# Hybrid transformer layer: mLSTM and attention mixer, routed experts, embedding gate

A Trainium2 kernel in raw Bass, and a series of changes to it. Each change is traced through the code, then its result is given.

Each engine runs its own program inside one block, and counting semaphores alone order them. Projection, attention and mLSTM stages come first, with weight chunks passing through a six-slot `ring` whose reuse is gated by `chunk_done`. The expert stage loops over `npass` passes and `PAIRS` expert pairs: the tensor engine gathers tokens into `aux`, accumulates gate-up sums with their bias in `hu`, transposes the activations and accumulates the down product in `po`. The vector engine builds `sel`, `onehot` and `ghot`, applies the clamped gate, and adds each scattered result to `xt` one pair late; the scalar engine evacuates `aux` and `po`. A final gate product, a sigmoid and the earlier projection `pple` complete the output.

## The inputs

The reference program's inputs, by name, type and shape:

~~~text
x: float32 [1, 256, 1024]
p: float32 [1, 1, 256, 256]
mix_norm_g: float32 [1, 1024]
w_in: float32 [1, 1024, 3600]
conv_w: float32 [1, 4, 1024]
conv_b: float32 [1, 1024]
igate_b: float32 [1, 8]
fgate_b: float32 [1, 8]
mlstm_head_g: float32 [1, 8, 64]
q_norm_g: float32 [1, 64]
k_norm_g: float32 [1, 64]
w_out: float32 [1, 1024, 1024]
ffn_norm_g: float32 [1, 1024]
w_router: float32 [1, 1024, 32]
b_router: float32 [1, 32]
w_gate_up: float32 [1, 32, 1024, 2048]
b_gate_up: float32 [1, 32, 2048]
w_down: float32 [1, 32, 1024, 1024]
b_down: float32 [1, 32, 1024]
ple_norm_g: float32 [1, 1024]
w_ple_gate: float32 [1, 1024, 1024]
w_ple_proj: float32 [1, 256, 1024]
~~~

## The kernel

This version passes the check below. Parts that the changes do not touch are left out, as marked.

~~~python
from contextlib import ExitStack
import concourse.bass as bass
from concourse import mybir
F32 = mybir.dt.float32
I32 = mybir.dt.int32
U32 = mybir.dt.uint32
ALU = mybir.AluOpType
ACT = mybir.ActivationFunctionType
AX = mybir.AxisListType
P = 128
EPS = 1e-6
LIMIT = 7.0
ALPHA = 1.702
TOP_K = 4
MASKED = -1.0e30
RING = 6
SLOTS = 64
def hybrid_layer(nc, x, p, mix_norm_g, w_in, conv_w, conv_b, igate_b, fgate_b, mlstm_head_g, q_norm_g,
                 k_norm_g, w_out, ffn_norm_g, w_router, b_router, w_gate_up, b_gate_up, w_down, b_down,
                 ple_norm_g, w_ple_gate, w_ple_proj, out):
    S, D = x.shape[1:]
    H, DH = mlstm_head_g.shape[1:]
    E = w_router.shape[2]
    PLE = p.shape[3]
    K = D // P
    TT = S // P
    W = H * DH
    CONV = conv_w.shape[1]
    PAIRS = E // 2
    NB = 512
    HALVES = D // NB
    IG = 4 * W
    MB = IG + 2 * H
    SECTIONS = [MB, MB + W, MB + 2 * W, 0, W, 2 * W, 3 * W]
    CHUNK_QK, CHUNK_WO_B, CHUNK_PLE, CHUNK_WO_A = 3, 7, 8, 9
    J_NORM, J_VB, J_QK, J_V, J_O, J_WO_B, J_PLE, J_WO_A = 0, 4, 6, 14, 16, 18, 22, 26
    JOB_CHUNK = [0, 0, 1, 1, 2, 2, 3, 3, 3, 3, 4, 4, 4, 4, 5, 5, 6, 6] + [7] * 4 + [8] * 4 + [9] * 8
    JOBS = len(JOB_CHUNK)
    MOE0 = 10
    LATE = 16 * 10
    GATE_STEPS = 10
    POST = 7
    CONSTS = 16
    PER_PAIR = K + K // 2
    TRI = P + S
    ROWS = 10
    QUADS = TT * HALVES
# ... lines 48 to 50 left out
    with ctx:
        def sb(name, shape, dt=F32):
            return ctx.enter_context(nc.sbuf_tensor(name, shape, dt))
        def sem(name):
            return ctx.enter_context(nc.semaphore(name))
        hu = ctx.enter_context(nc.psum_tensor("hu", [P, 4, NB], F32))
        po = ctx.enter_context(nc.psum_tensor("po", [P, 2, NB], F32))
        aux = ctx.enter_context(nc.psum_tensor("aux", [P, 2, NB], F32))
# ... lines 59 to 109 left out
        VX = TT * H * (DH + 1)
# ... lines 111 to 250 left out
        def slot(n, width, parts):
            return ring[:, n % RING, 0:parts * width].rearrange("p (k n) -> p k n", n=width)
        def wait_chunk(eng, n):
            eng.wait_ge(ring_full[n % RING], 16 * (n // RING + 1))
        def last_of_chunk(j):
            return j + 1 == JOBS or JOB_CHUNK[j + 1] != JOB_CHUNK[j]
        def done_job(j, ins):
            ins.then_inc(chunk_done if last_of_chunk(j) else job_ps, 1)
        def wait_job(eng, j):
            if last_of_chunk(j):
                eng.wait_ge(chunk_done, JOB_CHUNK[j] + 1)
            else:
                eng.wait_ge(job_ps, sum(not last_of_chunk(i) for i in range(j + 1)))
        QUAD_BANKS = [hu[:, 2, :], hu[:, 3, :], po[:, 0, :], po[:, 1, :]]
        def quad(buf, q):
            return buf[:, q // HALVES, (q % HALVES) * NB:(q % HALVES + 1) * NB]
        block = ctx.enter_context(nc.Block())
        @block.sync
        def _(sp):
            for tt in range(TT):
                sp.dma_start(xt[:, tt, :], x_src[:, tt, :]).then_inc(x_loaded[tt], 16)
            def load(n, dst, src):
                if n >= RING:
                    sp.wait_ge(chunk_done, n - RING + 1)
                sp.dma_start(dst, src).then_inc(ring_full[n % RING], 16)
            sp.wait_ge(zero_ready, 1)
            sp.dma_start(rows[0:1, :], mix_norm_g).then_inc(rows_loaded, 16)
            sp.dma_start(rows[1:2, :], ple_norm_g).then_inc(rows_loaded, 16)
# ... lines 279 to 284 left out
            load(0, slot(0, NB, K), w_in_k[:, :, SECTIONS[0]:SECTIONS[0] + NB])
            sp.wait_ge(zero_ready, 2)
            sp.dma_start(w_if[:, :, 0:2 * H], w_in_k[:, :, IG:IG + 2 * H]).then_inc(small_loaded, 16)
            sp.dma_start(ig_bias[:], igate_b.rearrange("o h -> h o")).then_inc(small_loaded, 16)
# ... lines 289 to 299 left out
            for j in range(4):
                sp.dma_start(bias[32 * j:32 * j + E, 0, :], b_gate_up[0][:, j * NB:(j + 1) * NB]).then_inc(late_loaded, 16)
            for j in range(HALVES):
                sp.dma_start(bias[32 * j:32 * j + E, 1, :], b_down[0][:, j * NB:(j + 1) * NB]).then_inc(late_loaded, 16)
            load(CHUNK_PLE, slot(CHUNK_PLE, D, PLE // P), w_pp_k)
            load(CHUNK_WO_A, slot(CHUNK_WO_A, D, 4), w_out_k[:, 0:4, :])
            def load_pair(it, pair):
                for c in range(PER_PAIR):
                    s = (MOE0 + c) % RING
                    sp.wait_ge(chunk_done, it * PER_PAIR + (MOE0 + c - RING + 1))
                    if c < K:
                        sp.dma_start(ring[:, s, :].rearrange("p (e n) -> p e n", e=2),
                                     gu_src[c, :, bass.ds(pair * 2, 2), :]).then_inc(ring_full[s], 16)
                    else:
                        j = c - K
                        sp.dma_start(ring[:, s, :].rearrange("p (e n) -> p e n", e=2),
                                     dn_src[j, :, bass.ds(pair * 2, 2), :]).then_inc(ring_full[s], 16)
# ... lines 317 to 324 left out
            for c in range(2):
                s = (MOE0 + c) % RING
                sp.wait_ge(chunk_done, npass * (PER_PAIR * PAIRS) + (MOE0 + c - RING + 1))
                sp.dma_start(slot(MOE0 + c, D, 4), w_pg_k[:, 4 * c:4 * c + 4, :]).then_inc(ring_full[s], 16)
            for q in range(QUADS):
                sp.wait_ge(fin_step, 2 * q + 2)
                sp.dma_start(quad(out_dst, q), quad(xs, q)).then_inc(stored, 16)
            sp.wait_ge(stored, 16 * TT * HALVES)
        @block.gpsimd
        def _(pool):
            g = nc.gpsimd
            g.memset(rows, 0.0).then_inc(zero_ready, 1)
            g.memset(w_if, 0.0).then_inc(zero_ready, 1)
            g.memset(ident[:], 0.0).then_inc(zero_ready, 1)
            g.memset(sel_gate[:], 0.0).then_inc(zero_ready, 1)
            pool.wait_ge(zero_ready, 4)
            g.affine_select(out=ident[:], in_=ident[:], compare_op=ALU.not_equal, fill=1.0, base=0,
                            pattern=[[-1, P]], channel_multiplier=1).then_inc(const_ready, 1)
# ... lines 343 to 349 left out
            g.memset(zrow[:], 0.0).then_inc(const_ready, 1)
            g.memset(tri[:], 1.0).then_inc(zero_ready, 1)
            g.memset(before[:], 1.0).then_inc(zero_ready, 1)
            g.memset(sel_head[:], 0.0).then_inc(zero_ready, 1)
            g.iota(dist[:, 0:P], pattern=[[1, P]], base=0, channel_multiplier=-1,
                   allow_small_or_imprecise_dtypes=True).then_inc(zero_ready, 1)
            g.iota(dist[:, P:TRI], pattern=[[1, S]], base=-P, channel_multiplier=-1,
                   allow_small_or_imprecise_dtypes=True).then_inc(zero_ready, 1)
            pool.wait_ge(zero_ready, 9)
            g.affine_select(out=dist[:, 0:P], in_=dist[:, 0:P], compare_op=ALU.is_ge, fill=MASKED, base=0,
                            pattern=[[-1, P]], channel_multiplier=1).then_inc(const_ready, 1)
# ... lines 361 to 374 left out
            def mask_decay(h):
                pool.wait_ge(dmat_ready, h + 1)
                d = dmat[:, h % 2, :].rearrange("p (b s) -> p b s", b=3)[:, 0:3:2, :]
                g.tensor_tensor(d, d, tri[:].rearrange("p (o s) -> p o s", o=1).to_broadcast([P, 2, P]),
                                ALU.mult).then_inc(dmask_ready, 1)
            def head_squares(grp):
                pool.wait_ge(post_step, POST * grp + 4)
                c = grp * S
                g.tensor_tensor(hm[:, :, W + c:W + c + S], hm[:, :, c:c + S], hm[:, :, c:c + S], ALU.mult)\
                 .then_inc(post_sq, 1)
            for h in range(4):
                mask_decay(h)
            pool.wait_ge(late_loaded, LATE)
            for tt in range(TT):
                pool.wait_ge(og_ready, tt + 1)
                g.tensor_tensor(og[:, tt, :], og[:, tt, :], g_head[:], ALU.mult).then_inc(ogg_ready, 1)
            for h in range(4, 7):
                mask_decay(h)
            head_squares(0)
            mask_decay(7)
            head_squares(1)
            pool.wait_ge(wr_loaded, 16)
            pool.wait_ge(cols_ready, 1)
            g.tensor_tensor(w_r[:], w_r[:], cols[:, :, 9:10].to_broadcast([P, K, E]), ALU.mult).then_inc(wr_ready, 1)
            pool.wait_ge(x2_ready, 12)
            g.memset(ghotT, 0.0).then_inc(ghotT_ready, 1)
            g.memset(out_s, 0.0).then_inc(out_s_ready, HALVES)
            g.memset(sel_expert[:], 0.0).then_inc(zero_ready, 1)
            pool.wait_ge(zero_ready, 10)
            for j in range(4):
                v = sel_expert[32 * j:32 * j + 32]
                g.affine_select(out=v, in_=v, compare_op=ALU.not_equal, fill=1.0, base=0,
                                pattern=[[-1, E], [0, SLOTS]], channel_multiplier=1).then_inc(sel_built, 1)
        @block.tensor
        def _(pe):
            mm = nc.tensor.matmul
            tr = nc.tensor.transpose
            def evacuated(j):
                if j < J_VB:
                    pe.wait_ge(normed_ready, j - J_NORM + 1)
                elif j < J_QK:
                    pe.wait_ge(vb_ready, j - J_VB + 1)
                elif j < J_V:
# ... lines 418 to 426 left out
                else:
                    pe.wait_ge(x2_ready, QUADS + j - J_WO_A + 1)
            def job(j):
                n = JOB_CHUNK[j]
# ... lines 431 to 489 left out
            def norm_transposes(i):
                pe.wait_ge(normed_ready, i + 1)
                if i >= 2:
                    pe.wait_ge(bqT_ready, i - 1)
                elif i == 0:
                    pe.wait_ge(gate_step, GATE_STEPS)
                for j in range(4):
                    last = tr(aux[:, i % 2, j * P:(j + 1) * P], normed[:, i % 2, j * P:(j + 1) * P], ident[:])
                last.then_inc(normT_ps, 1)
# ... lines 499 to 507 left out
            def head_rows(h):
                return slice(DH * (h % 2), DH * (h % 2) + DH)
            def moba_scores(h):
                if h == 0:
                    pe.wait_ge(bqT_ready, 4)
                if h >= 2:
                    pe.wait_ge(bias_ready, h - 1)
                r = head_rows(h)
                q, k = bqT[r, h // 2, :], bqT[r, 4 + h // 2, :]
                mm(po[:, h % 2, 0:P], q[:, 0:P], k[:, 0:P], start=True, stop=True)
                mm(po[:, h % 2, P:TRI], q[:, P:S], k, start=True, stop=True).then_inc(bscore_ps, 1)
            def moba_transposes(h):
                pe.wait_ge(pn_ready, 2 * h + 2)
                if h == 0:
                    pe.wait_ge(acol_ready, 1)
                    pe.wait_ge(emc_ready, 1)
                if h >= 2:
                    pe.wait_ge(pnT_ready, h - 1)
                for b in range(3):
                    last = tr((aux[:, 0, :] if h % 2 else hu[:, 2, :])[:, b * P:(b + 1) * P],
                              smat[:, h % 2, b * P:(b + 1) * P], ident[:])
                last.then_inc(pnT_ps, 1)
            def moba_values(h):
                pe.wait_ge(pnT_ready, h + 1)
                if h == 0:
                    pe.wait_ge(vb_ready, TT)
                if h % 2 == 0 and h >= 4:
                    pe.wait_ge(bo_ready, h // 2 - 1)
                r = head_rows(h)
                v = vb[:, :, h * DH:(h + 1) * DH]
                bank = aux[:, 1, :] if h // 2 % 2 else hu[:, 3, :]
                mm(bank[r, 0:S], v[:, 0, :], dmat[:, h % 2, 0:S], start=True, stop=False)
                mm(bank[r, P:S], v[:, 1, :], dmat[:, h % 2, S:TRI], start=False, stop=True).then_inc(bo_ps, 1)
            moba_scores(0)
            moba_scores(1)
# ... lines 543 to 549 left out
            def mlstm_scores(h):
                pe.wait_ge(qk_ready, K)
                if h == 0:
                    pe.wait_ge(const_ready, CONSTS)
                    pe.wait_ge(pnT_ready, H)
                if h >= 2:
                    pe.wait_ge(smat_ready, h - 1)
                mm((aux[:, 0, :] if h % 2 else hu[:, 2, :])[:, 0:S], sel_head[:, h, :], negm[:], start=True, stop=True)
                r = head_rows(h)
                q, k = qkT[r, h // 2, :], qkT[r, 4 + h // 2, :]
                mm(po[:, h % 2, 0:S], k[:, 0:P], q, start=True, stop=True)
                mm(po[:, h % 2, S:TRI], k[:, P:S], q[:, P:S], start=True, stop=True).then_inc(mscore_ps, 1)
            def mlstm_num(h):
                pe.wait_ge(smat_ready, h + 1)
# ... lines 564 to 572 left out
                mm(bank[:, n:2 * n], s[:, P:S], vx[:, 0, h, :], start=True, stop=False)
                mm(bank[:, n:2 * n], s[:, S:TRI], vx[:, 1, h, :], start=False, stop=True).then_inc(num_ps, 1)
            def output_transposes(grp):
                pe.wait_ge(hm_ready, grp + 1)
                bank = aux[:, 0, :] if grp else hu[:, 2, :]
                for j in range(2):
                    for tt in range(TT):
                        c = grp * S + j * P
                        last = tr(bank[:, j * S + tt * P:j * S + (tt + 1) * P], hm[:, tt, c:c + P], ident[:])
                last.then_inc(hmT_ps, 1)
# ... lines 583 to 595 left out
            for k in range(PLE // P):
                for tt in range(TT):
                    last = tr(hu[:, 1, k * S + tt * P:k * S + tt * P + P], pt_in[:, tt, k * P:(k + 1) * P], ident[:])
            last.then_inc(pT_ps, 1)
            mlstm_num(6)
            pe.wait_ge(pT_ready, 1)
            job(J_PLE)
            mlstm_num(7)
# ... lines 604 to 612 left out
            def quad_transposes(q):
                for j in range(4):
                    last = tr(QUAD_BANKS[q][:, j * P:(j + 1) * P], quad(xt, q)[:, j * P:(j + 1) * P], ident[:])
                last.then_inc(xq_ps, 1)
            def logits(tt):
                pe.wait_ge(xq_ready, HALVES * (tt + 1))
                for k in range(K):
                    last = mm(aux[:, tt, 0:E], hT[:, k, tt * P:(tt + 1) * P], w_r[:, k, :], start=(k == 0), stop=(k == K - 1))
                last.then_inc(logit_ps, 1)
            job(J_WO_A + 4)
            job(J_WO_A + 5)
            for q in range(2):
                pe.wait_ge(x2_ready, 2 * QUADS + q + 1)
                quad_transposes(q)
            job(J_WO_A + 6)
# ... lines 628 to 630 left out
            for q in range(2, 4):
                pe.wait_ge(x2_ready, 2 * QUADS + q + 1)
                quad_transposes(q)
            logits(1)
# ... lines 635 to 639 left out
            mm(hu[:, 0, 2 * E:3 * E], ones[:], mask[:, 0, :], start=True, stop=False)
            mm(hu[:, 0, 2 * E:3 * E], ones[:], mask[:, 1, :], start=False, stop=True).then_inc(pos_ps, 1)
            def gather():
                for k in range(K):
                    for tt in range(TT):
                        last = mm(aux[:, k // 4, (k % 4) * P:(k % 4 + 1) * P], h2[:, tt, k * P:(k + 1) * P],
                                  onehot[:, tt, :, :].rearrange("p e s -> p (e s)"), start=(tt == 0), stop=(tt == TT - 1))
                    if k % 4 == 3:
                        last.then_inc(xg_ps, 1)
            def scatter(tt):
                for n in range(HALVES):
                    last = mm(po[:, n, :], ghotT[:, tt * P:(tt + 1) * P], out_s[:, n * NB:(n + 1) * NB],
                              start=True, stop=True)
                last.then_inc(scatter_ps, 1)
            pe.wait_ge(onehot_ready, 1)
            pe.wait_ge(xs_ready, 2 * TT)
            gather()
            pe.wait_ge(npass_ready, 1)
            npass = pe.value_load(npass_i[0:1, 0:1], min_val=1, max_val=S // SLOTS)
            with pe.Fori(0, npass) as ps:
                with pe.Fori(0, PAIRS) as pair:
                    it = ps * PAIRS + pair
                    for k in range(K):
                        if k == 0:
                            pe.wait_ge(xg_ready, it * 2 + 2)
                        if k == 1:
                            pe.wait_ge(sel_ready, it + 1)
                            for j in range(4):
                                mm(hu[:, j, :], sel[32 * j:32 * j + E, :], bias[32 * j:32 * j + E, 0, :], start=False,
                                   stop=False, skip_group_check=True)
                        if k == 2:
                            pe.wait_ge(out_s_ready, it * 2 + 2)
                            pe.wait_ge(ghotT_ready, it + 1)
                            scatter(0)
                        if k == 4:
                            pe.wait_ge(y_done, it * QUADS + 2)
                            scatter(1)
                        if k == 5:
                            pe.wait_ge(ghot_ready, it + 1)
                            for tt in range(TT):
                                last = tr(aux[:, 0, tt * P:(tt + 1) * P], ghot[:, tt, :, :].rearrange("p e s -> p (e s)"),
                                          ident[:])
                            last.then_inc(ghotT_ps, 1)
                        s = (MOE0 + k) % RING
                        pe.wait_ge(ring_full[s], it * 32 + 16 * ((MOE0 + k) // RING + 1))
                        for j in range(4):
                            for e in range(2):
                                last = mm(hu[e * SLOTS:(e + 1) * SLOTS, j, :], xg[:, k, e * SLOTS:(e + 1) * SLOTS],
                                          ring[:, s, e * 2048 + j * NB:e * 2048 + (j + 1) * NB],
                                          start=(k == 0), stop=(k == K - 1), skip_group_check=True)
                        last.then_inc(chunk_done, 1)
                    pe.wait_ge(onehot_ready, it + 2)
                    pe.wait_ge(ghotT_ready, it + 2)
                    gather()
                    for c in range(2):
                        pe.wait_ge(xg_ready, it * 2 + (3 + c))
                        pe.wait_ge(act_ready, it * 2 + (c + 1))
                        for b in range(4):
                            c0 = (2 * c + b // 2) * 2 * P + b % 2
                            last = tr(aux[:, c, b * P:(b + 1) * P], act_s[:, c0:c0 - b % 2 + 2 * P:2], ident[:])
                        last.then_inc(actT_ps, 1)
                    pe.wait_ge(y_done, it * QUADS + QUADS)
                    for n in range(HALVES):
                        mm(po[:, n, :], sel[32 * n:32 * n + E, :], bias[32 * n:32 * n + E, 1, :], start=True, stop=False,
                           skip_group_check=True)
                    for j in range(K // 2):
                        c = K + j
                        s = (MOE0 + c) % RING
                        if j % 2 == 0:
                            pe.wait_ge(actT_ready, it * 2 + (j // 2 + 1))
                        pe.wait_ge(ring_full[s], it * 32 + 16 * ((MOE0 + c) // RING + 1))
                        for f in range(2):
                            for n in range(HALVES):
                                for e in range(2):
                                    o = (e * 2 + f) * D + n * NB
                                    last = mm(po[e * SLOTS:(e + 1) * SLOTS, n, :],
                                              actT[:, 2 * j + f, e * SLOTS:(e + 1) * SLOTS], ring[:, s, o:o + NB],
                                              start=False, stop=(j == K // 2 - 1 and f == 1),
                                              skip_group_check=True)
                        last.then_inc(chunk_done, 1)
            pe.wait_ge(out_s_ready, npass * (2 * PAIRS) + 2)
            pe.wait_ge(ghotT_ready, npass * PAIRS + 1)
            for tt in range(TT):
                pe.wait_ge(y_done, npass * (PAIRS * QUADS) + 2 * tt)
                scatter(tt)
            pe.wait_ge(y_done, npass * (PAIRS * QUADS) + QUADS)
            for q in range(QUADS):
                quad_transposes(q)
            for tt in range(TT):
                pe.wait_ge(hT_act, 8 + 4 * tt)
                pe.wait_ge(hT_dve, 8 + 4 * tt)
                for n in range(HALVES):
                    for k in range(K):
                        if tt == 0 and n == 0 and k % 4 == 0:
                            c = k // 4
                            pe.wait_ge(ring_full[(MOE0 + c) % RING], npass * (PAIRS * 32) + 16 * ((MOE0 + c) // RING + 1))
                        last = mm(hu[:, (tt * 2 + n) % 2, :] if tt == 0 else aux[:, n, :], hT[:, k, tt * P:(tt + 1) * P],
                                  slot(MOE0 + k // 4, D, 4)[:, k % 4, n * NB:(n + 1) * NB],
# ... lines 738 to 740 left out
        def _(dve):
            v = nc.vector
            def rstd(i):
                dve.wait_ge(root_ready, i + 1)
                v.reciprocal(stat[:, 16 + i:17 + i], stat[:, 8 + i:9 + i]).then_inc(rstd_ready, 1)
                dve.wait_ge(rstd_ready, i + 1)
                return stat[:, 16 + i:17 + i]
# ... lines 748 to 750 left out
            dve.wait_ge(cols_ps, 1)
            v.tensor_copy(cols[:].rearrange("p k r -> p (k r)"), aux[:, 0, 0:K * ROWS]).then_inc(cols_ready, 1)
            dve.wait_ge(cols_ready, 1)
            for k in range(4, K):
# ... lines 755 to 757 left out
            dve.wait_ge(gpart_ps, 1)
            v.tensor_copy(gpart, aux[:, 1, 0:S]).then_inc(gpart_ready, 1)
            def normed_half(i):
                ss = small[:, 0:H]
# ... lines 762 to 772 left out
            def normed_transposed(i):
                dve.wait_ge(normT_ps, i + 1)
                j, tt = 4 * (i // 2), i % 2
                v.tensor_scalar(bqT[:, j:j + 4, tt * P:(tt + 1) * P],
                                aux[:, i % 2, :].rearrange("p (j t) -> p j t", j=4),
                                cols[:, 0, 7 + i // 2:8 + i // 2], DH ** -0.5 if i < 2 else 1.0,
                                ALU.mult, ALU.mult).then_inc(bqT_ready, 1)
# ... lines 780 to 783 left out
            def gate(ins):
                n[0] += 1
                ins.then_inc(gate_step, 1)
                dve.wait_ge(gate_step, n[0])
# ... lines 788 to 808 left out
            def moba_max(h):
                dve.wait_ge(bscore_ps, h + 1)
                slope = 2.0 ** (-8.0 * (h + 1) / H)
                b = expo[:, h % 2, :]
                v.scalar_tensor_tensor(out=b, in0=dist[:], scalar=slope, in1=po[:, h % 2, 0:TRI],
                                       op0=ALU.mult, op1=ALU.add).then_inc(bias_ready, 1)
                dve.wait_ge(bias_ready, h + 1)
                v.tensor_reduce(negmax[:, h % 2, 0:1], b[:, 0:P], AX.X, ALU.max, negate=True).then_inc(bmax_ready, 1)
                v.tensor_reduce(negmax[:, h % 2, 1:2], b[:, P:TRI], AX.X, ALU.max, negate=True).then_inc(bmax_ready, 1)
# ... lines 818 to 839 left out
            def residual(j):
                wait_job(dve, j)
                i = j - J_WO_B if j < J_PLE else QUADS + j - J_WO_A
                if i >= QUADS:
                    dve.wait_ge(x2_ready, i - QUADS + 1)
                x_q = quad(xt, i % QUADS)
                v.tensor_tensor(x_q, x_q, hu[:, j % 2, :], ALU.add).then_inc(x2_ready, 1)
            post = [0]
            def step(ins):
                post[0] += 1
                ins.then_inc(post_step, 1)
                dve.wait_ge(post_step, post[0])
            def mlstm_output(grp):
                heads = slice(4 * grp, 4 * grp + 4)
                def st(c):
                    return small[:, 64 + 8 * c:72 + 8 * c].rearrange("p (t h) -> p t h", t=TT)
                def wide(c):
                    return st(c).rearrange("p t (h o) -> p t h o", o=1).to_broadcast([P, TT, 4, DH])
# ... lines 858 to 876 left out
            def routed(ins, wait=True):
                steps[0] += 1
                ins.then_inc(route, 1)
                if wait:
                    dve.wait_ge(route, steps[0])
            def route_tile(tt):
                dve.wait_ge(ss_ready, TT + HALVES * (tt + 1))
                c = 24 + 2 * tt
                v.tensor_tensor(stat[:, 2 + tt:3 + tt], stat[:, c:c + 1], stat[:, c + 1:c + 2], ALU.add).then_inc(sum_ready, 1)
# ... lines 886 to 928 left out
            def one_hot(first):
                v.tensor_tensor(onehot, iota_s[:].rearrange("p (a b s) -> p a b s", a=1, b=1).to_broadcast([P, TT, 2, SLOTS]),
                                posm[:, :, first].rearrange("p t (e o) -> p t e o", o=1).to_broadcast([P, TT, 2, SLOTS]),
                                ALU.is_equal).then_inc(onehot_ready, 1)
# ... lines 933 to 941 left out
            routed(v.reciprocal(stat[:, 36:38], stat[:, 34:36]))
            for tt in range(TT):
                v.tensor_scalar(gates[:, tt, :], gates[:, tt, :], stat[:, 36 + tt:37 + tt], None, ALU.mult)\
                 .then_inc(gates_ready, 1)
            dve.wait_ge(gates_ready, TT)
            def add_y(tt):
                for n in range(HALVES):
                    q = tt * HALVES + n
                    v.tensor_tensor(quad(xt, q), quad(xt, q), po[:, n, :], ALU.add).then_inc(y_done, 1)
            dve.wait_ge(sel_built, 4)
            dve.wait_ge(npass_ready, 1)
            npass = dve.value_load(npass_i[0:1, 0:1], min_val=1, max_val=S // SLOTS)
            with dve.Fori(0, npass) as ps:
                with dve.Fori(0, PAIRS) as pair:
                    it = ps * PAIRS + pair
                    dve.wait_ge(chunk_done, it * PER_PAIR + MOE0)
                    v.tensor_copy(sel.rearrange("p (e s) -> p e s", e=2), sel_expert[:, bass.ds(pair * 2, 2), :])\
                     .then_inc(sel_ready, 1)
                    dve.wait_ge(onehot_ready, it + 1)
                    gp = gates[:, :, bass.ds(pair * 2, 2)]
                    v.tensor_tensor(ghot, onehot, gp.rearrange("p t (e o) -> p t e o", o=1)
                                    .to_broadcast([P, TT, 2, SLOTS]), ALU.mult).then_inc(ghot_ready, 1)
                    dve.wait_ge(ghot_ready, it + 1)
                    dve.wait_ge(xg_ps, it * 2 + 2)
                    one_hot(bass.ds(pair * 2 + 2, 2))
                    for tt in range(TT):
                        dve.wait_ge(scatter_ps, it * TT + (tt + 1))
                        add_y(tt)
                    dve.wait_ge(y_done, it * QUADS + QUADS)
                    dve.wait_ge(chunk_done, it * PER_PAIR + (MOE0 + K))
                    for c in range(2):
                        v.tensor_scalar(glu[:, c * NB:(c + 1) * NB], hu[:, c, :], LIMIT, None, ALU.min)\
                         .then_inc(glu_ready, 1)
                    for c in range(2):
                        v.tensor_scalar(lin[:, c * NB:(c + 1) * NB], hu[:, 2 + c, :], LIMIT, -LIMIT, ALU.min, ALU.max)\
                         .then_inc(lin_ready, 1)
                    dve.wait_ge(lin_ready, it * 2 + 2)
                    for c in range(2):
                        q = slice(c * NB, (c + 1) * NB)
                        dve.wait_ge(sig_ready, it * 2 + (c + 1))
                        v.tensor_tensor(glu[:, q], glu[:, q], sig[:, q], ALU.mult).then_inc(gated_ready, 1)
                        dve.wait_ge(gated_ready, it * 2 + (c + 1))
                        v.scalar_tensor_tensor(out=act_s[:, q], in0=lin[:, q], scalar=1.0, in1=glu[:, q],
                                               op0=ALU.add, op1=ALU.mult).then_inc(act_ready, 1)
                dve.wait_ge(onehot_ready, ps * PAIRS + (PAIRS + 1))
                v.tensor_scalar(posm[:], posm[:], -float(SLOTS), None, ALU.add).then_inc(posm_step, 1)
                dve.wait_ge(posm_step, ps + 1)
            for tt in range(TT):
                dve.wait_ge(scatter_ps, npass * (PAIRS * TT) + (tt + 1))
                add_y(tt)
            def quad_columns(q):
                dve.wait_ge(xq_ps, QUADS + q + 1)
                for j in range(4):
                    k = 4 * (q % HALVES) + j
                    v.tensor_scalar(hT[:, k, q // HALVES * P:(q // HALVES + 1) * P], QUAD_BANKS[q][:, j * P:(j + 1) * P],
                                    cols[:, k, 1:2], None, ALU.mult).then_inc(hT_dve, 1)
            for tt in range(TT):
                quad_columns(2 * tt + 1)
            for tt in range(TT):
                dve.wait_ge(ss_ready, 3 * TT + HALVES * (tt + 1))
                c = 28 + 2 * tt
                v.tensor_tensor(stat[:, 4 + tt:5 + tt], stat[:, c:c + 1], stat[:, c + 1:c + 2], ALU.add).then_inc(sum_ready, 1)
                rstd(2 * TT + tt)
            for q in range(QUADS):
                dve.wait_ge(fin_sig, q + 1)
                v.tensor_tensor(quad(xs, q), quad(lin2, q), quad(pple, q), ALU.mult).then_inc(fin_step, 1)
                dve.wait_ge(fin_step, 2 * q + 1)
                v.tensor_tensor(quad(xs, q), quad(xs, q), quad(xt, q), ALU.add).then_inc(fin_step, 1)
        @block.scalar
        def _(act):
            a = nc.scalar
            def root(i, src, wait):
                if wait:
                    act.wait_ge(sum_ready, i - 1)
                a.activation(stat[:, 8 + i:9 + i], src, ACT.Sqrt, scale=1.0 / D, bias=eps_t[:]).then_inc(root_ready, 1)
            act.wait_ge(const_ready, 2)
            for tt in range(TT):
# ... lines 1019 to 1027 left out
            for i in range(4):
# ... lines 1029 to 1032 left out
                act.wait_ge(nstat, 2 * i + 1)
                a.activation(small[:, 2 * H:3 * H], small[:, 0:H], ACT.Sqrt, scale=1.0 / DH, bias=eps_t[:]).then_inc(nroot, 1)
                if i == 0:
                    act.wait_ge(gate_step, 3)
                    a.activation(fln, fneg, ACT.Exp).then_inc(gate_act, 1)
                    act.wait_ge(gate_act, 1)
                    a.activation(fln, fln, ACT.Ln, bias=1.0).then_inc(gate_act, 1)
            act.wait_ge(gcol_ps, 1)
            a.activation(emc[:].rearrange("p t h -> p (t h)"), hu[:, 3, 0:TT * H], ACT.Exp).then_inc(emc_ready, 1)
            for tt in range(TT):
                wait_job(act, J_VB + tt)
                a.copy(vb[:, tt, :], hu[:, tt, :]).then_inc(vb_ready, 1)
            def moba_exp(h):
                act.wait_ge(bmax_ready, 2 * h + 2)
                if h >= 2:
                    act.wait_ge(pnT_ps, h - 1)
                for tt, (lo, hi) in enumerate(((0, P), (P, TRI))):
                    a.activation(smat[:, h % 2, lo:hi], expo[:, h % 2, lo:hi], ACT.Exp, bias=negmax[:, h % 2, tt:tt + 1],
                                 accum_out=psum_[:, h % 2, tt:tt + 1]).then_inc(prob_ready, 1)
            def moba_pair(i):
                act.wait_ge(bo_ps, 2 * i + 2)
                a.copy(mixT[:, 4 + i, :], (aux[:, 1, :] if i % 2 else hu[:, 3, :])[:, 0:S]).then_inc(bo_ready, 1)
            moba_exp(0)
            moba_exp(1)
            for h in range(H):
                act.wait_ge(pnT_ps, h + 1)
                if h >= 2:
                    act.wait_ge(bo_ps, h - 1)
                a.copy(dmat[:, h % 2, :], (aux[:, 0, :] if h % 2 else hu[:, 2, :])[:, 0:TRI]).then_inc(pnT_ready, 1)
                if h + 2 < H:
                    moba_exp(h + 2)
# ... lines 1064 to 1069 left out
            def v_tile(tt):
                wait_job(act, J_V + tt)
                a.copy(vx[:, tt, :, 0:DH], hu[:, tt, :].rearrange("p (h d) -> p h d", h=H)).then_inc(v_ready, 1)
            def decay(h):
                act.wait_ge(expo_ready, 2 * h + 2)
                if h == 0:
                    act.wait_ge(bo_ps, H)
                a.activation(dmat[:, h % 2, :], expo[:, h % 2, :], ACT.Exp).then_inc(dmat_ready, 1)
            def numerator(h):
                act.wait_ge(num_ps, h + 1)
                a.copy(num[:, :, h, :], (aux[:, 1, :] if h % 2 else hu[:, 3, :])[:, 0:2 * (DH + 1)]
                       .rearrange("p (t d) -> p t d", t=TT)).then_inc(num_ready, 1)
            def ple_tile(q):
                wait_job(act, J_PLE + q)
                a.copy(quad(pple, q), hu[:, (J_PLE + q) % 2, :]).then_inc(pple_ready, 1)
            def head_roots(grp):
                act.wait_ge(post_step, POST * grp + 5)
                a.activation(small[:, 88:96], small[:, 80:88], ACT.Sqrt, scale=1.0 / DH, bias=eps_t[:]).then_inc(post_act, 1)
            def output_tile(grp):
                act.wait_ge(hmT_ps, grp + 1)
                a.copy(mixT[:, 2 * grp:2 * grp + 2, :].rearrange("p k s -> p (k s)"),
                       aux[:, 0, :] if grp else hu[:, 2, :]).then_inc(hmT_ready, 1)
            v_tile(0)
            moba_pair(3)
# ... lines 1094 to 1096 left out
            for h in range(6):
                if h < TT:
                    wait_job(act, J_O + h)
                    a.activation(og[:, h, :], hu[:, h, :], ACT.Sigmoid).then_inc(og_ready, 1)
                numerator(h)
                decay(h + 2)
                if h == 4:
                    head_roots(0)
            act.wait_ge(pT_ps, 1)
            a.copy(pT.rearrange("p k s -> p (k s)"), hu[:, 1, :]).then_inc(pT_ready, 1)
            numerator(6)
            ple_tile(0)
# ... lines 1109 to 1115 left out
            def quad_squares(q, col):
                a.activation(quad(junk, q), quad(xt, q), ACT.Square, accum_out=stat[:, col:col + 1]).then_inc(ss_ready, 1)
            for q in range(QUADS):
                act.wait_ge(x2_ready, 2 * QUADS + q + 1)
                quad_squares(q, 24 + q)
                if q % 2 == 1:
                    root(TT + q // 2, stat[:, 2 + q // 2:3 + q // 2], True)
                act.wait_ge(xq_ps, q + 1)
                tt, n = divmod(q, HALVES)
                a.copy(hT[:, 4 * n:4 * n + 4, tt * P:(tt + 1) * P], QUAD_BANKS[q].rearrange("p (j t) -> p j t", j=4))\
                 .then_inc(xq_ready, 1)
            for tt in range(TT):
                act.wait_ge(negtop_ready, tt + 1)
                a.activation(gates[:, tt, :], lg[:, tt, :], ACT.Exp, bias=stat[:, 32 + tt:33 + tt]).then_inc(route_exp, 1)
            def gathered(count):
                for c in range(2):
                    act.wait_ge(xg_ps, count + (c + 1))
                    a.copy(xg[:, 4 * c:4 * c + 4, :].rearrange("p k s -> p (k s)"), aux[:, c, :]).then_inc(xg_ready, 1)
            gathered(0)
            act.wait_ge(npass_ready, 1)
            npass = act.value_load(npass_i[0:1, 0:1], min_val=1, max_val=S // SLOTS)
            with act.Fori(0, npass) as ps:
                with act.Fori(0, PAIRS) as pair:
                    it = ps * PAIRS + pair
                    act.wait_ge(ghotT_ps, it + 1)
                    a.copy(ghotT, aux[:, 0, 0:S]).then_inc(ghotT_ready, 1)
                    for c in range(2):
                        act.wait_ge(glu_ready, it * 2 + (c + 1))
                        a.activation(sig[:, c * NB:(c + 1) * NB], glu[:, c * NB:(c + 1) * NB], ACT.Sigmoid,
                                     scale=ALPHA).then_inc(sig_ready, 1)
                    gathered(it * 2 + 2)
                    for c in range(2):
                        act.wait_ge(actT_ps, it * 2 + (c + 1))
                        a.copy(actT[:, 4 * c:4 * c + 4, :].rearrange("p k s -> p (k s)"), aux[:, c, :])\
                         .then_inc(actT_ready, 1)
                    act.wait_ge(chunk_done, it * PER_PAIR + (MOE0 + PER_PAIR))
                    for n in range(HALVES):
                        a.copy(out_s[:, n * NB:(n + 1) * NB], po[:, n, :]).then_inc(out_s_ready, 1)
            for q in range(QUADS):
                act.wait_ge(y_done, npass * (PAIRS * QUADS) + (q + 1))
                quad_squares(q, 28 + q)
            for tt in range(TT):
                q = 2 * tt
                act.wait_ge(xq_ps, QUADS + q + 1)
                for j in range(4):
                    a.activation(hT[:, j, tt * P:(tt + 1) * P], QUAD_BANKS[q][:, j * P:(j + 1) * P], ACT.Copy,
                                 scale=cols[:, j, 1:2]).then_inc(hT_act, 1)
            for tt in range(TT):
                root(2 * TT + tt, stat[:, 4 + tt:5 + tt], True)
            for q in range(QUADS):
                tt, n = divmod(q, HALVES)
                act.wait_ge(rstd_ready, 2 * TT + tt + 1)
                act.wait_ge(fin_ps, q + 1)
                a.activation(quad(lin2, q), hu[:, n, :] if tt == 0 else aux[:, n, :], ACT.Sigmoid,
                             scale=stat[:, 16 + 2 * TT + tt:17 + 2 * TT + tt]).then_inc(fin_sig, 1)
_INS = ['x', 'p', 'mix_norm_g', 'w_in', 'conv_w', 'conv_b', 'igate_b', 'fgate_b', 'mlstm_head_g', 'q_norm_g',
        'k_norm_g', 'w_out', 'ffn_norm_g', 'w_router', 'b_router', 'w_gate_up', 'b_gate_up', 'w_down', 'b_down',
        'ple_norm_g', 'w_ple_gate', 'w_ple_proj']
def kernel(**inputs):
    import numpy as np
    import concourse.bacc as bacc
    from concourse.bass_utils import run_bass_kernel_spmd
    nc = bacc.Bacc("TRN2", target_bir_lowering=False, num_devices=1)
    arrays, args = {}, []
    for name in _INS:
        a = np.ascontiguousarray(inputs[name])
        arrays[f"in_{name}"] = a
        args.append(nc.dram_tensor(f"in_{name}", a.shape, mybir.dt.from_np(a.dtype), kind="ExternalInput").ap())
    args.append(nc.dram_tensor("out_x", inputs["x"].shape, F32, kind="ExternalOutput").ap())
# ... lines 1185 to 1188 left out
~~~

## The check

Each version is built for the chip and then run in the instruction-level simulator with its race detector on. The run must end, and the outputs must be finite and agree with the reference within bounds. A version can fail by a data race (a PSUM bank conflict among them), a semaphore race, a deadlock, NaN or inf, wrong values, a read of memory that it has not written, or a refusal by the build. The simulator fills memory that was never written with NaN and refuses most reads of bytes that still belong to an earlier tile.

## Change 1, to the kernel above

~~~diff
--- before.py
+++ after.py
@@ -659,6 +659,9 @@
             with pe.Fori(0, npass) as ps:
                 with pe.Fori(0, PAIRS) as pair:
                     it = ps * PAIRS + pair
+                    pe.wait_ge(sel_ready, it + 1)
+                    for j in range(4):
+                        mm(hu[:, j, :], sel[32 * j:32 * j + E, :], bias[32 * j:32 * j + E, 0, :], start=True, stop=False, skip_group_check=True)
                     for k in range(K):
                         if k == 0:
                             pe.wait_ge(xg_ready, it * 2 + 2)
@@ -686,7 +689,7 @@
                             for e in range(2):
                                 last = mm(hu[e * SLOTS:(e + 1) * SLOTS, j, :], xg[:, k, e * SLOTS:(e + 1) * SLOTS],
                                           ring[:, s, e * 2048 + j * NB:e * 2048 + (j + 1) * NB],
-                                          start=(k == 0), stop=(k == K - 1), skip_group_check=True)
+                                          start=False, stop=(k == K - 1), skip_group_check=True)
                         last.then_inc(chunk_done, 1)
                     pe.wait_ge(onehot_ready, it + 2)
                     pe.wait_ge(ghotT_ready, it + 2)
@@ -954,7 +957,6 @@
             with dve.Fori(0, npass) as ps:
                 with dve.Fori(0, PAIRS) as pair:
                     it = ps * PAIRS + pair
-                    dve.wait_ge(chunk_done, it * PER_PAIR + MOE0)
                     v.tensor_copy(sel.rearrange("p (e s) -> p e s", e=2), sel_expert[:, bass.ds(pair * 2, 2), :])\
                      .then_inc(sel_ready, 1)
                     dve.wait_ge(onehot_ready, it + 1)
@@ -1152,7 +1154,7 @@
                     for n in range(HALVES):
                         a.copy(out_s[:, n * NB:(n + 1) * NB], po[:, n, :]).then_inc(out_s_ready, 1)
             for q in range(QUADS):
-                act.wait_ge(y_done, npass * (PAIRS * QUADS) + (q + 1))
+                act.wait_ge(y_done, npass * (PAIRS * QUADS) + QUADS + (q + 1))
                 quad_squares(q, 28 + q)
             for tt in range(TT):
                 q = 2 * tt
~~~

The change adds four bias matmuls into `hu` with `start=True` ahead of the `k` loop, makes the expert matmuls `start=False`, drops the vector engine's `chunk_done` wait before `sel` is rewritten, and raises a scalar `y_done` target by `QUADS`. Two things are to be checked: whether each pair's `hu` total contains the gate-up bias exactly once, and whether `y_done` reaches every count now awaited before `quad_squares`.

The added matmuls write the gate-up bias into all four `hu` banks with `start=True`, and the expert matmuls add to it. The block under `if k == 1:` remains and adds the same product again, so every `hu` total holds the bias twice. `add_y` raises `y_done` by 4 per pair and 4 after the loop, to `npass * (PAIRS * QUADS) + 4`. The scalar engine now asks for 1 to 4 more than that and would never pass.

Those faults show when outputs are compared or after the loop. An earlier one concerns `sel`, which the down-bias matmuls read after `pe.wait_ge(y_done, it * QUADS + QUADS)`. The deleted wait asked for `chunk_done` 22 in pair 1, which includes all 12 chunks of pair 0. Now the vector engine copies pair 1's columns into `sel` directly after its second `act_ready`. The latest vector-engine counts that pair 0's down-bias matmuls have waited for are `act_ready` 2 and `y_done` 4, both raised before that copy. Nothing orders the copy against their read, so `sel` is raced in the first pair.

Verdict: it fails with a data race.

Result: the version failed with a data race.

~~~text
RaceCondition: Single-core race (core 0)
READ(dmat) without proper synchronization with prior op WRITE(dmat) which is DVE instruction #219, but this READ is only synchronized with DVE instructions through #218.
Prior Instruction I-1729 : DVE TensorCopy out=[dt.float32@dmat_set:[[768, 128], [1, 128]]] in=[dt.float32@attn_set:R[DVE_tmp_1736][[4128, 128], [1, 128]]]  update:S[sel_ready]++1
Current Instruction I-1170 :  PE Matmult wait:S[y_done]>=R[PE_tmp_1167] out=[dt.float32@po_set:[[1024, 128], [1, 512]]] in=[dt.float32@bias_set+512:[[1024, 32], [1, 512]], dt.float32@dmat_set:[[768, 32], [1, 128]]] start_tensor_calc=True stop_tensor_calc=False tile_size=(32, 128) tile_position=(0, 0) 
~~~

## Change 2, to the kernel above

~~~diff
--- before.py
+++ after.py
@@ -986,9 +986,6 @@
                 dve.wait_ge(onehot_ready, ps * PAIRS + (PAIRS + 1))
                 v.tensor_scalar(posm[:], posm[:], -float(SLOTS), None, ALU.add).then_inc(posm_step, 1)
                 dve.wait_ge(posm_step, ps + 1)
-            for tt in range(TT):
-                dve.wait_ge(scatter_ps, npass * (PAIRS * TT) + (tt + 1))
-                add_y(tt)
             def quad_columns(q):
                 dve.wait_ge(xq_ps, QUADS + q + 1)
                 for j in range(4):
@@ -1128,10 +1125,10 @@
                 act.wait_ge(negtop_ready, tt + 1)
                 a.activation(gates[:, tt, :], lg[:, tt, :], ACT.Exp, bias=stat[:, 32 + tt:33 + tt]).then_inc(route_exp, 1)
             def gathered(count):
+                act.wait_ge(xg_ps, count)
                 for c in range(2):
-                    act.wait_ge(xg_ps, count + (c + 1))
                     a.copy(xg[:, 4 * c:4 * c + 4, :].rearrange("p k s -> p (k s)"), aux[:, c, :]).then_inc(xg_ready, 1)
-            gathered(0)
+            gathered(1)
             act.wait_ge(npass_ready, 1)
             npass = act.value_load(npass_i[0:1, 0:1], min_val=1, max_val=S // SLOTS)
             with act.Fori(0, npass) as ps:
~~~

The change removes the two `add_y` calls after the vector engine's expert loop, and makes `gathered` wait once on `xg_ps` for `count` before copying both `aux` banks, with the first call passing 1. Two things are to be checked: whether `y_done` still reaches the counts awaited after the loop, and whether the `xg_ps` wait covers both banks of the gather that each `gathered` call copies.

Inside the loop `add_y` raises `y_done` by 4 per pair, ending at `npass * (PAIRS * QUADS)`. After the loop the tensor engine asks for that count plus `2 * tt`, then plus 4, and the scalar engine asks for plus 1 to 4. With the last two `add_y` calls removed the count stands 4 short, so the tensor engine would stop at tt = 1 and the scalar engine at q = 0.

That stop lies behind the loop. Before it, the first `gather()` runs 16 matmuls: k = 0 to 3 into `aux[:, 0, :]` and k = 4 to 7 into `aux[:, 1, :]`, with one `xg_ps` increment after k = 3 and one after k = 7. `gathered(1)` waits once, for 1, which is reached after k = 3. Its copy at c = 0 is covered. Its copy at c = 1 reads `aux[:, 1, :]` with no further wait, while the matmuls of k = 4 to 7 write that bank. Two engines use one PSUM bank on the same partitions, unordered, ahead of the first pair.

Verdict: it fails with a data race.

Result: the version failed with a data race.

~~~text
PsumBankConflict: PSUM bank conflict (core 0): Activation READ(aux) and the earlier PE WRITE(aux) both use PSUM bank 7, partitions 0-31, and nothing orders them: the earlier instruction is PE instruction #407 and engine Activation is only synchronized with PE instructions through #399. Two engines may not access one 2048-byte PSUM bank within the same 32-partition quadrant at the same time, reads included and whether or not their bytes overlap (here partitions 0-127 on PE and 0-127 on Activation): the bank is one single-ported RAM per partition and the hardware does not arbitrate. On trn2 the NEFF runs to completion and NRT reports TRAINIUM_NC_ERROR_TYPE_PSUM_COLLISION (NRT_EXEC_COMPLETED_WITH_ERR, code 1004), a colliding read can return corrupted data and a colliding Activation or DVE write is mostly dropped; measured for every pairing of a PE write, an Activation read or write and a DVE read or write in one block, clean across quadrants and across banks. Order the two with a semaphore wait, or put them on different banks. (neuron-cc's scheduler fences such pairs, in a pass concourse does not run; Tile serializes the accesses to each PSUM bank.)
[cut]
~~~

## Change 3, to the kernel above

~~~diff
--- before.py
+++ after.py
@@ -659,6 +659,9 @@
             with pe.Fori(0, npass) as ps:
                 with pe.Fori(0, PAIRS) as pair:
                     it = ps * PAIRS + pair
+                    pe.wait_ge(sel_ready, it + 1)
+                    for j in range(4):
+                        mm(hu[:, j, :], sel[32 * j:32 * j + E, :], bias[32 * j:32 * j + E, 0, :], start=True, stop=False, skip_group_check=True)
                     for k in range(K):
                         if k == 0:
                             pe.wait_ge(xg_ready, it * 2 + 2)
~~~

The change adds, ahead of each pair's `k` loop, a `sel_ready` wait and four bias matmuls into `hu` with `start=True`, leaving the existing bias matmuls at `k == 1` and the expert matmuls as they were. Two things are to be checked: whether each `hu` total contains the bias exactly once, and whether the previous pair's reads of `hu` into `glu` and `lin` finish before the added matmuls write.

The added matmuls write 128 partitions and 512 columns of each `hu` bank. At k = 0 the expert matmuls follow with `start=(k == 0)` true, e = 0 on partitions 0 to 63 and e = 1 on 64 to 127, each over 512 columns. The Trainium skill's page "PSUM — Partial Sum Buffer" says such a matmul clears the bits of its bank and quadrants and overwrites, and that matmul writes land in issue order. The added product is replaced everywhere, and the block under `if k == 1:` adds the bias once.

After reading `hu` into `glu` and `lin`, the vector engine waits for `lin_ready` and for `sig_ready`, which the scalar engine raises only behind `glu_ready`. Its next `sel` copy comes after both waits, and the tensor engine waits for that copy's `sel_ready` before the added matmuls. In pair `it` the copy needs `chunk_done` of `it * PER_PAIR + MOE0`, supplied by the ten job chunks and the pairs before, so the wait is met. The same count puts the added reads of `sel` ahead of its next rewrite.

Verdict: it passes the check.

Result: the version passed the check.
